# A change to a kernel

A Trainium2 kernel in raw Bass. Each change is traced through the code before it is run; then its result is given, and at the end why.

## The inputs

From the reference program:

~~~python
D_MODEL = 1024
BATCH = 1
SEQ = 256
DEPTH = 2
GRID_W = 64
CTX_LEN = 256
HEAD_DIM = 64
MIX_WIDTH = 1024
N_MOD = 9
FFN_HIDDEN = 2816
NORM_EPS = 1e-6
FOURIER_GROUPS = 4
FOURIER_WIDTH = FOURIER_GROUPS * HEAD_DIM
GLA_HEADS = 6
GLA_DK = 64
GLA_DV = 128
GLA_GATE_RANK = 16
GLA_TAU = 16.0
GLA_CHUNK = 64
CONV_GROUPS = 4
CONV_WIDTH = CONV_GROUPS * HEAD_DIM
CONV_TAPS = 3
DIFF_HEADS = 6
DIFF_DV = 2 * HEAD_DIM
Q_BLOCK = 128
ROPE_THETA = 10000.0
ROPE_AXIS_DIM = HEAD_DIM // 2
N_EVEN = (DEPTH + 1) // 2
N_ODD = DEPTH // 2
EVEN_SPLITS = (FOURIER_WIDTH, GLA_HEADS * GLA_DK, GLA_HEADS * GLA_DK, GLA_HEADS * GLA_DV, GLA_HEADS * GLA_DV, GLA_GATE_RANK, GLA_GATE_RANK)
EVEN_IN = sum(EVEN_SPLITS)
ODD_SPLITS = (CONV_WIDTH, CONV_WIDTH, CONV_WIDTH, DIFF_HEADS * 2 * HEAD_DIM, DIFF_HEADS * 2 * HEAD_DIM, DIFF_HEADS * DIFF_DV)
ODD_IN = sum(ODD_SPLITS)
N_MIXERS = 2
RET_QK_DIM = 256
RET_HEADS = D_MODEL // RET_QK_DIM
RET_V_DIM = 2 * RET_QK_DIM
RET_CHUNK = 128
def setup_inputs(seed=0):
    out = dict(first_inputs(seed))
    for name, value in second_inputs(seed + 1).items():
        if name != "x":
            out[name + "_2"] = value
    return out
def setup_inputs(seed=0):
    import zlib
    import numpy as np
    out = dict(_drawn_inputs(seed))
    spreads = {}
    factors = {'ada_b': 2.928,
     'norm_ffn1': 4.454,
     'norm_ffn2': 4.954,
     'gla_gate_b': 6.765,
     'gla_norm': 5.666,
     'conv_b': 187.438,
     'lambda_q1': 8.0,
     'lambda_k1': 8.0,
     'lambda_q2': 3.47,
     'diff_norm': 25.463,
     'rel_bias_2': 5.267}
    for name, (base, spread) in spreads.items():
        noise = np.random.default_rng([zlib.crc32(name.encode()), seed]).standard_normal(out[name].shape)
        drawn = base * np.exp(spread * noise) if base else spread * noise
        out[name] = jnp.asarray(drawn.astype(out[name].dtype))
    for name, factor in factors.items():
        out[name] = (out[name] * factor).astype(out[name].dtype)
    return out
~~~

## The kernel

This version passes the check below. Parts that the changes do not touch are left out, as marked.

~~~python
import math
from contextlib import ExitStack
import numpy as np
import concourse.bass as bass
from concourse import mybir
P = 128
F32 = mybir.dt.float32
F32R = mybir.dt.float32r
ALU = mybir.AluOpType
ACT = mybir.ActivationFunctionType
AX = mybir.AxisListType.X
D = 1024
KC = D // P
T = 256
TB = T // P
# ... lines 16 to 19 left out
EPS_LN = 1e-5
# ... lines 21 to 42 left out
XN, MID, TEMPS, WORK = 0, 32768, 90496, 106880
# ... lines 44 to 47 left out
        self.name, self.sem, self.step, self.value, self.at = name, sem, step, 0, {}
# ... lines 49 to 51 left out
    def then_inc(self, signal, *events):
        signal.value += signal.step
        for event in events:
            assert self.ins is None or signal.at[event] == signal.value, (signal.name, event)
            assert self.ins is not None or event not in signal.at, (signal.name, event)
            signal.at[event] = signal.value
        if self.ins is not None:
            self.ins.then_inc(signal.sem, signal.step)
# ... lines 60 to 65 left out
    def wait_ge(self, signal, event):
        if self.eng is None:
            return
        n = signal.at[event]
        if n > self.waited.get(signal.name, 0):
            self.eng.wait_ge(signal.sem, n)
            self.waited[signal.name] = n
    def matmul(self, out, lhsT, rhs, start, stop, loose=False):
        return Issued(self.eng and self.eng.matmul(out, lhsT, rhs, start=start, stop=stop, skip_group_check=loose))
    def transpose(self, out, in_):
        return Issued(self.eng and self.eng.transpose(out, in_, self.k.ident[:, :]))
    def activation(self, out, in_, func, scale=1.0, bias=0.0, accum=None):
        if accum is None:
            return Issued(self.eng and self.eng.activation(out, in_, func, bias=bias, scale=scale))
        return Issued(self.eng and self.eng.activation(out, in_, func, bias=bias, scale=scale, accum_out=accum))
    def tensor_tensor(self, out, a, b, op):
        return Issued(self.eng and self.eng.tensor_tensor(out, a, b, op))
# ... lines 83 to 86 left out
    def scalar_tensor_tensor(self, out, a, s, b, op0, op1):
        return Issued(self.eng and self.eng.scalar_tensor_tensor(out, a, s, b, op0, op1))
# ... lines 89 to 100 left out
    def bank(self, name, signal, event, hold=False, of=None):
        if of is not None:
            b = of[self.turns.get(of, 0) % len(of)]
            self.turns[of] = self.turns.get(of, 0) + 1
        else:
            while self.turn in self.holds:
                self.turn = (self.turn + 1) % 8
            b = self.turn
            self.turn = (b + 1) % 8
        if hold:
            self.holds.add(b)
        if b in self.used:
            self.wait_ge(*self.used[b])
        self.used[b] = (signal, event)
        self.k.bank_at[name] = b
        return self.k.psum[b]
# ... lines 117 to 128 left out
        at = (layer * MODS + part) * KC
        return self.mod_t[:, at:at + KC, :]
    def place(self, name, at, shape, dtype=F32):
        key = (name, at)
        if key not in self.placed:
            self.placed[key] = self.nc.alloc_sbuf_tensor_at(name, shape, dtype, offset=self.work + at)
        return self.placed[key]
    def out_of(self, name):
        return self.psum[self.bank_at[name]]
# ... lines 138 to 141 left out
def take(e, name, w, k0, kn, c0, cn, split=True, book=False):
# ... lines 143 to 146 left out
        u.name, u.index, u.kn, u.cn, u.split = name, len(k.stream), kn, cn, split
        u.src = w[k0 * P:(k0 + kn) * P, c0:c0 + cn].rearrange("(k p) c -> p k c", p=P)
# ... lines 149 to 187 left out
def dve_split(e, name, ahead=2):
    k = e.k
    end = min(k.units[name].turn + ahead + 1, len(k.split))
    while e.splits < end:
        u = k.split[e.splits]
        e.wait_ge(k.w_hi, u.index)
        e.tensor_tensor(u.lo_flat, u.raw_flat, u.hi_flat.bitcast(F32), ALU.subtract).then_inc(k.w_lo, u.index)
        e.splits += 1
# ... lines 196 to 202 left out
def project(e, u, c, x, n, bank, ks=range(KC), k0=0, start=True, stop=True):
    for kk in ks:
        wait_operand(e, x, kk)
        last = product3(e, bank[:, 0:n], u.hi[:, kk - k0, c:c + P], u.lo[:, kk - k0, c:c + P], x.hi[:, kk, 0:n],
                        x.lo[:, kk, 0:n], start and kk == ks[0], stop and kk == ks[-1])
    return last
def project_first(e, us, x, n, names, taken, aside={}, order=range(KC)):
# ... lines 210 to 219 left out
    for kk in order[1:]:
        if kk in aside:
            aside[kk](e)
        wait_operand(e, x, kk)
        for i in range(4):
            u, c = us[i // 2], (i % 2) * P
            last = product3(e, banks[i][:, 0:n], u.hi[:, kk, c:c + P], u.lo[:, kk, c:c + P], x.hi[:, kk, 0:n],
# ... lines 227 to 230 left out
def project_rows(e, u, x, tb, bank):
    for kk in range(KC):
        wait_operand(e, x, kk)
        last = product3(e, bank[:, 0:256], x.hi[:, kk, tb * P:(tb + 1) * P], x.lo[:, kk, tb * P:(tb + 1) * P],
# ... lines 235 to 238 left out
        bank = e.bank(names[q], *taken[q])
        project(e, u, q * P, x, n, bank).then_inc(e.k.product, names[q])
    u.last = names[1]
# ... lines 242 to 249 left out
    layer, at = divmod(i, MODS * 4)
    u = take(e, ("ada", i), k.io["ada_w"][layer], 0, KC, at * 256, 256, split=False)
    e.wait_ge(k.scalar, "cs")
    bank = e.bank(("ada", part), k.scalar, ("ada", part), hold=True) if c == 0 else k.out_of(("ada", part))
    for kk in range(KC):
        g = kk % 4
        mm = e.matmul(bank[32 * g:32 * g + 32, 0:256], k.cs[:, kk, 6 - 2 * c:38 - 2 * c], u.raw[:, kk, :], c == 0 and kk < 4,
                      c == 3 and kk >= 4, loose=True)
        if kk >= 4:
            mm.then_inc(k.product, ("ada", i, kk))
    u.last = ("ada", i, KC - 1)
# ... lines 261 to 269 left out
    bank = e.bank(("fold", part), k.vector, ("mod", part))
# ... lines 271 to 273 left out
        mm = e.matmul(bank[:, 8 * j:8 * j + 8], k.ada_rows[:, part % 2, j * P:(j + 1) * P], k.fold[:, :], True, True)
# ... lines 275 to 300 left out
    at = part * KC
# ... lines 302 to 343 left out
    for kk in range(1, KC - 1):
# ... lines 345 to 354 left out
def act_std(e, name, ncol, width, eps, stat, done):
    k = e.k
    e.wait_ge(k.product, done)
    e.activation(k.rs[:, 0:ncol], stat[:, 0:ncol], ACT.Sqrt, scale=1.0 / width,
                 bias=k.eps[:, 0:1] if eps == EPS_RMS else k.eps[:, 1:2]).then_inc(k.scalar, ("std", name))
def dve_diags(e, name, ncol):
    k = e.k
    e.wait_ge(k.scalar, ("std", name))
    e.reciprocal(k.rs2[:, 0:ncol], k.rs[:, 0:ncol]).then_inc(k.vector, ("rstd", name))
# ... lines 364 to 370 left out
def pe_keep_busy(e, n):
    k = e.k
    bank = e.bank("spare", None, None)
    del e.used[k.bank_at["spare"]]
    for _ in range(n):
        e.matmul(bank[:, 0:P], k.ident[:, :], k.ones[:, :], True, True)
def pe_rms_rows(e, nid, n, taken):
    k = e.k
    stat = e.bank(("stat", nid), k.scalar, ("std", nid))
    if e.ada_next >= ADA_STEPS:
        pe_keep_busy(e, 5)
    e.wait_ge(k.pooled, ("sum", nid, KC - 2))
    for tb in range(n // P):
        e.matmul(stat[:, tb:tb + 1], k.acc[:, tb * P:(tb + 1) * P], k.ones[:, 0:1], tb == 0, False, loose=True)
    e.wait_ge(k.scalar, ("square", nid, KC - 1))
    for tb in range(n // P):
        mm = e.matmul(stat[:, tb:tb + 1], k.sq[:, (KC - 1) % 2, tb * P:(tb + 1) * P], k.ones[:, 0:1], False, True, loose=True)
    mm.then_inc(k.product, ("stat", nid))
# ... lines 389 to 397 left out
def act_prenorm(e, nid, n, layer, part, first):
# ... lines 399 to 403 left out
    last = n // T - 1
    for kk in range(KC):
        for c in range(n // T):
# ... lines 407 to 409 left out
            done = [("part", nid, kk, c)] + [(("x", nid), "hi", kk)] * (c == last)
            ins.then_inc(k.scalar, *done)
        if kk == 1:
            act_split(e, first, ahead=1)
def dve_prenorm(e, nid, n, layer, part, gain, first):
# ... lines 415 to 420 left out
    e.scalar_tensor_tensor(k.coef[:, :, :], k.mod(layer, part + 1), 1.0, g, ALU.add, ALU.mult).then_inc(
# ... lines 422 to 425 left out
    def scaled(kk):
# ... lines 427 to 429 left out
        for c in range(n // T):
            cs = slice(c * T, (c + 1) * T)
            done = [("scaled", nid, kk, c)] + [("scaled", nid, kk)] * (c == n // T - 1)
            e.scalar_tensor_tensor(k.tmp[:, kk % 2, cs], k.hT[:, kk, cs], k.coef[:, kk, c:c + 1], rows[:, cs],
                                   ALU.mult, ALU.mult).then_inc(k.vector, *done)
    scaled(0)
    for kk in range(KC):
# ... lines 437 to 448 left out
def dve_gate(e, stage, layer, part, factor):
# ... lines 450 to 452 left out
    e.tensor_scalar(k.gate[:, :, :], k.mod(layer, part), factor, ALU.mult).then_inc(k.vector, ("gate", stage))
def dve_gated(e, stage, half, kk, name, done, n):
    k = e.k
    bank = k.out_of(name)
    e.wait_ge(k.product, done)
    e.wait_ge(k.vector, ("gate", stage))
# ... lines 459 to 462 left out
    ins.then_inc(k.vector, ("h", stage, half, kk))
NORMED_BY = {"c0": 0, "att_out": 1, "c1": 2}
def dve_residual(e, stage, half, kk, name, done, first):
    k = e.k
    bank = k.out_of(name)
    e.wait_ge(k.product, done)
    if half == first:
        if stage in NORMED_BY:
            e.wait_ge(k.pooled, ("normed", NORMED_BY[stage], kk))
        ins = e.scalar_tensor_tensor(k.hT[:, kk, 0:T], k.hT[:, kk, 0:T], ALPHA, bank[:, 0:T], ALU.mult, ALU.add)
    else:
        e.wait_ge(k.vector, ("h", stage, half - 1, kk))
        ins = e.tensor_tensor(k.hT[:, kk, 0:T], k.hT[:, kk, 0:T], bank[:, 0:T], ALU.add)
# ... lines 476 to 483 stand in the diff
                k.pooled, ("total", which, kk))
        else:
            e.tensor_copy(k.acc[:, 0:T], k.hT[:, 0, 0:T]).then_inc(k.pooled, ("total", which, 0))
# ... lines 487 to 490 left out
def out_name(f, half, m):
    return (f, "out", half, m)
def pe_ffn(e, f, w_in, w_out, x, n, between, gate):
    k, e.ada_owed = e.k, True
    for half, (j0, jn) in enumerate(HALVES):
        for j in range(j0, j0 + jn, 2):
            names = [in_name(f, j, base, q) for base in range(2) for q in range(2)]
            taken = [(k.scalar, (f, "silu", j, q)) for q in range(2)] + [(k.vector, (f, "gated", j, q)) for q in range(2)]
# ... lines 499 to 503 left out
            else:
                for base in range(2):
                    u = take(e, (f, "in", j, base), w_in, 0, KC, base * FFN + j * P, 256)
                    pe_pair(e, u, x, n, names[2 * base:2 * base + 2], taken[2 * base:2 * base + 2])
            between(e)
# ... lines 509 to 511 left out
        for c in range(KC // 2):
            names = [out_name(f, half, 2 * c + q) for q in range(2)]
            banks = [e.bank(names[q], k.vector, ("h", f, half, 2 * c + q)) for q in range(2)]
            for part in range(2):
                u = take(e, (f, "out", half, c, part), w_out, j0 + part * hk, hk, c * 256, 256)
                for q in range(2):
                    project(e, u, q * P, hid, n, banks[q], range(part * hk, part * hk + hk), part * hk, part == 0,
# ... lines 519 to 524 stand in the diff
        e.wait_ge(k.product, in_name(f, j, 0, q))
        if j:
            e.wait_ge(k.vector, (f, "gated", j - 2, q))
        e.activation(k.sg[:, q, 0:n], k.out_of(in_name(f, j, 0, q))[:, 0:n], ACT.Silu).then_inc(k.scalar, (f, "silu", j, q))
    def hid_hi(half, j0, j, q):
        hid = hidden(k, (f, half))
        e.wait_ge(k.vector, (f, "gated", j, q))
        if half:
            e.wait_ge(k.product, (out_name(f, 0, KC - 1), 1))
        e.activation(hid.hi[:, j - j0 + q, 0:n], k.tmp[:, q, 0:n], ACT.Copy).then_inc(k.scalar, (hid.tag, "hi", j - j0 + q))
    for half, (j0, jn) in enumerate(HALVES):
        for j in range(j0, j0 + jn, 2):
# ... lines 537 to 544 left out
                act_split(e, (f, "in", j, 1))
                hid_hi(half, j0, j, 0)
                hid_hi(half, j0, j, 1)
            between(e)
# ... lines 549 to 555 stand in the diff
            between(e)
def dve_ffn(e, f, n, between, gate, update):
    k, e.ada_owed = e.k, True
    def gated(half, j0, j, q):
# ... lines 560 to 562 left out
        if j == 0 and f in NORMED_BY:
            e.wait_ge(k.pooled, ("normed", NORMED_BY[f], KC - 1))
# ... lines 565 to 567 left out
        e.tensor_tensor(k.tmp[:, q, 0:n], k.out_of(in_name(f, j, 1, q))[:, 0:n], k.sg[:, q, 0:n], ALU.mult).then_inc(
            k.vector, (f, "gated", j, q))
        e.wait_ge(k.scalar, (hid.tag, "hi", j - j0 + q))
        e.tensor_tensor(hid.lo[:, j - j0 + q, 0:n], k.tmp[:, q, 0:n], hid.hi[:, j - j0 + q, 0:n].bitcast(F32),
                        ALU.subtract).then_inc(k.vector, (hid.tag, "lo", j - j0 + q))
    for half, (j0, jn) in enumerate(HALVES):
        for j in range(j0, j0 + jn, 2):
            dve_split(e, (f, "in", j, 0))
            if j:
                dve_split(e, (f, "in", j, 1))
            gated(half, j0, j, 0)
            gated(half, j0, j, 1)
            between(e)
# ... lines 581 to 586 stand in the diff
            update(e, half, 2 * c + 1, out_name(f, half, 2 * c + 1), (out_name(f, half, 2 * c + 1), 1))
            between(e)
def pe_tiles(e, s, w, cols, x, n, taken, between, aside={}, order=range(KC)):
    names = [(s, c, q) for c in cols for q in range(2)]
    us = [take(e, (s, c), w, 0, KC, c, 256) for c in cols[0:2]]
    project_first(e, us, x, n, names[0:4], [taken(i) for i in range(4)], aside, order)
    between(e)
    for a, c in enumerate(cols[2:], 2):
        u = take(e, (s, c), w, 0, KC, c, 256)
        pe_pair(e, u, x, n, names[2 * a:2 * a + 2], [taken(2 * a), taken(2 * a + 1)])
        between(e)
# ... lines 598 to 607 left out
MIX_COLS = [0, 256, 512, 768]
def pe_mix_out(e, s, w, x, n, between, aside={}):
    e.ada_owed = True
    pe_tiles(e, s, w, MIX_COLS, x, n, lambda i: (e.k.vector, ("h", s, 1, i)), between, aside)
def act_mix_out(e, s, between, after):
    e.ada_owed = True
    over_tiles(e, s, MIX_COLS, act_split, lambda i, name: after(e, 1, i), between)
def dve_mix_out(e, s, between, update):
    e.ada_owed = True
    over_tiles(e, s, MIX_COLS, dve_split, lambda i, name: update(e, 1, i, name, name), between)
def pe_deep_out(e, s, w, x, n):
    k = e.k
    for c in range(KC // 2):
        names = [(s, 256 * c, q) for q in range(2)]
        banks = [e.bank(names[q], k.vector, ("h", s, 1, 2 * c + q)) for q in range(2)]
        for k0 in (0, KC):
            u = take(e, (s, c, k0), w, k0, KC, c * 256, 256)
            for q in range(2):
# ... lines 626 to 675 stand in the diff
        if split:
            e.activation(k.x2.hi[:, kk, 0:T], k.tmp[:, kk % 2, 0:T], ACT.Identity, bias=bias).then_inc(
                k.scalar, (("ln", which), "hi", kk))
        else:
            e.activation(k.hT[:, kk, 0:T], k.tmp[:, kk % 2, 0:T], ACT.Identity, bias=bias).then_inc(
                k.scalar, ("normed", which, kk))
# ... lines 682 to 697 stand in the diff
                e.wait_ge(k.vector, (("ln", which), "lo", kk - 2))
            else:
                e.wait_ge(k.scalar, ("normed", which, kk - 2))
        e.scalar_tensor_tensor(k.tmp[:, kk % 2, 0:T], k.hT[:, kk, 0:T], gain, rows[:, 0:T], ALU.mult, ALU.mult).then_inc(
            k.vector, ("scaled", "ln", which, kk))
        if split:
# ... lines 704 to 715 stand in the diff
    return ap.rearrange("p (a b) -> p a b", b=1)
class Even:
    def __init__(self, k):
# ... lines 719 to 731 left out
        two, last = k.place("gla_att", XN, [P, 2, 2, n]), k.place("gla_st2", XN + 8192, [P, 2, 7, P])
# ... lines 733 to 746 left out
        at = 64 * (par ^ hl)
# ... lines 748 to 750 left out
EVEN_OUT, EVEN_HEADS = (0, 1, 2, 3), (4, 5, 6, 7)
FOURIER = [(c, s) for c in range(2) for s in range(2)]
def sp_even_early(e):
    k = e.k
    t = Even(k)
    e.wait_ge(k.pooled, "gw_zeros")
# ... lines 757 to 773 left out
    bank = e.bank("even_g", k.scalar, "zg")
    project(e, u, 0, x, n, bank).then_inc(k.product, "even_g")
    u.last = "even_g"
    for i, c0 in enumerate(EVEN_ROWS):
        u = take(e, ("even", c0), w, 0, KC, c0, 256)
        for tb in range(4):
            bank = e.bank(("even", c0, tb), k.vector, ("rows", c0, tb))
            project_rows(e, u, x, tb, bank).then_inc(k.product, ("even", c0, tb))
        u.last = ("even", c0, 3)
# ... lines 783 to 803 left out
        bank = e.bank(("gates", m, d), k.vector, ("biased", m, d))
# ... lines 805 to 808 left out
    bank = e.bank(("four_d", c), k.scalar, ("four_y", c))
# ... lines 810 to 813 left out
        for tb in range(2):
# ... lines 815 to 822 left out
def pe_pair_inside(e, t, m):
    k = e.k
    for d in range(2):
        bank = e.bank(("keys", m, d), k.scalar, ("ksn", m, d))
        e.wait_ge(k.vector, ("ks", m, d))
        for tb in range(4):
            mm = e.transpose(bank[:, tb * P:(tb + 1) * P], t.ks[:, m, d, tb * P:(tb + 1) * P])
        mm.then_inc(k.product, ("keys", m, d))
    for d in range(2):
        e.wait_ge(k.pooled, ("kd", m, d))
        e.wait_ge(k.vector, ("qd", m, d))
        banks = [e.bank(("inside", m, d, hl), k.vector, ("min", m, d, hl)) for hl in range(2)]
        for tb in range(4):
# ... lines 836 to 857 left out
        for tb in range(4):
# ... lines 859 to 879 left out
        bank = e.bank(("gla_turn", hd), k.vector, ("gla_y", hd), of=EVEN_HEADS)
        e.wait_ge(k.vector, ("normed", "gla", hd))
        for tb in range(4):
            mm = e.transpose(bank[:, tb * P:(tb + 1) * P], t.turned(hd)[:, tb * P:(tb + 1) * P])
        mm.then_inc(k.product, ("gla_turn", hd))
def pe_even_out(e):
# ... lines 886 to 888 left out
    taken = lambda i: (k.vector, ("h", s, 1, i), False, EVEN_OUT if i < 4 else None)
# ... lines 890 to 979 left out
        for tb in range(4):
# ... lines 981 to 998 left out
        at = c0 - 1024
        for tb in range(4):
# ... lines 1001 to 1150 left out
    bank = e.bank(("rope", tag, i), k.vector, ("rope_sin", tag, i))
# ... lines 1152 to 1183 left out
        self.sq = k.place("df_sq", MID + 48192, [P, P])
# ... lines 1185 to 1192 left out
ODD_OUT, ODD_CHUNKS = (4, 5, 6, 7), (2, 3, 4, 5, 6, 7, 0, 1)
# ... lines 1194 to 1221 left out
        bank = e.bank((s, col, j), k.scalar, ("raw", "odd", i))
        project(e, u, j * P, x, n, bank).then_inc(k.product, (s, col, j))
        u.last = (s, col, j)
# ... lines 1225 to 1228 left out
        c, tb = divmod(b, 4)
# ... lines 1230 to 1232 left out
        bank = e.bank(("odd_v", c, tb), k.vector, ("odd_v", c, tb), of=ODD_V)
# ... lines 1234 to 1257 left out
def pe_odd_out(e):
    k, s = e.k, ("mix", 1)
    e.ada_owed = True
    taken = lambda i: (k.vector, ("h", s, 1, i), False, ODD_OUT if i < 4 else None)
# ... lines 1262 to 1273 left out
    bank = e.bank(("diff_turn", i), k.scalar, ("aT", i), of=ODD_TURN)
    e.wait_ge(k.vector, ("diff_a", i))
    for kb in range(4):
        mm = e.transpose(bank[:, kb * P:(kb + 1) * P], t.e[:, i % t.NS, 0, kb * P:(kb + 1) * P])
# ... lines 1278 to 1281 left out
    g, at = divmod(i, 4)
    bank = e.bank(("diff_o", g), k.vector, ("diff_normed", 4 * g + 3), of=ODD_SUM) if at == 0 else k.out_of(("diff_o", g))
# ... lines 1284 to 1286 left out
        mm = e.matmul(bank[:, at * P:(at + 1) * P], t.aT[:, i % t.NS, kb, :], t.v[:, kb, hd * P:(hd + 1) * P], kb == 0, kb == 3)
# ... lines 1288 to 1290 left out
    bank = e.bank(("diff_f", g), k.vector, (("mix", 1), "lo", 3 + 2 * g), of=ODD_SCORES)
    for i in range(4 * g, 4 * g + 4):
        e.wait_ge(k.vector, ("diff_normed", i))
        mm = e.transpose(bank[:, (i % 4) * P:(i % 4 + 1) * P], t.o[:, i, :])
# ... lines 1295 to 1309 left out
        bank = k.out_of((*name, j))
# ... lines 1311 to 1377 left out
def dve_odd(e):
# ... lines 1379 to 1397 left out
    def spread(g):
# ... lines 1399 to 1404 left out
    def normed(g):
        js = slice(4 * g, 4 * g + 4)
        e.wait_ge(k.scalar, ("diff_std", g))
        e.reciprocal(t.norm[:, 2, js], t.norm[:, 1, js]).then_inc(k.vector, ("diff_rstd", g))
        e.wait_ge(k.vector, ("diff_rstd", g))
        e.tensor_tensor(t.norm[:, 2, js], t.norm[:, 2, js], t.sc[:, js, 6], ALU.mult).then_inc(k.vector, ("diff_scale", g))
        e.wait_ge(k.vector, ("diff_scale", g))
        for i in range(4 * g, 4 * g + 4):
            e.tensor_scalar(t.o[:, i, :], k.out_of(("diff_o", g))[:, (i % 4) * P:(i % 4 + 1) * P], t.norm[:, 2, i:i + 1],
                            ALU.mult).then_inc(k.vector, ("diff_normed", i))
# ... lines 1415 to 1422 left out
        c, tb = divmod(b, 4)
# ... lines 1424 to 1498 left out
class Retention:
# ... lines 1500 to 1510 left out
        self.S = k.place("rt_S", XN + 16384, [P, RET_HEADS, 384])
        self.y = k.place("rt_y", XN + 22528, [P, 2, TB, RET_DV])
        self.sq = k.place("rt_sq", XN + 30720, [P, RET_DV])
        self.out = Operand("ret", k.place("rt_hi", MID, [P, 16, T], F32R), k.place("rt_lo", MID + 32768, [P, 16, T], F32R))
        self.dst = [(self.q if m < 8 else self.k)[:, m % 8, :] for m in range(16)]
    def sums(self, hd, tb=None):
        return self.sc[:, hd, 0, :] if tb is None else self.sc[:, hd, 0, tb:tb + 1]
    def neg_mean(self, hd, tb=None):
        return self.sc[:, hd, 1, :] if tb is None else self.sc[:, hd, 1, tb:tb + 1]
    def spread(self, hd, tb=None):
        return self.sc[:, hd, 2, :] if tb is None else self.sc[:, hd, 2, tb:tb + 1]
    def rstd(self, hd, tb=None):
# ... lines 1523 to 1549 left out
        for tb in range(TB):
            bank = e.bank(("ret_v", c, tb), k.vector, ("ret_v", c, tb))
            project_rows(e, u, x, tb, bank).then_inc(k.product, ("ret_v", c, tb))
        u.last = ("ret_v", c, 1)
# ... lines 1554 to 1567 left out
    bank = e.bank(("ret_s", hd), k.vector, ("ret_S", hd))
    e.wait_ge(k.vector, ("turned", "ret", 15))
    for jb, (i0, i1, at) in enumerate(((0, T, 0), (P, T, T))):
# ... lines 1571 to 1579 left out
    bank = e.bank(("ret_o", hd, 0), k.scalar, ("ret_y", hd, 0))
    e.matmul(bank[:, :], t.S[:, hd, 0:P], t.v[:, 0, vs], True, True).then_inc(k.product, ("ret_o", hd, 0))
    bank = e.bank(("ret_o", hd, 1), k.scalar, ("ret_y", hd, 1))
# ... lines 1583 to 1587 left out
        bank = e.bank(("ret_t", hd, i), k.vector, ("ret_gated", hd, i))
# ... lines 1589 to 1604 left out
        for tb in range(TB):
# ... lines 1606 to 1612 left out
        for tb in range(TB):
# ... lines 1614 to 1618 left out
        e.activation(t.rstd(hd), t.spread(hd), ACT.Sqrt, scale=1.0 / RET_DV, bias=k.eps[:, 1:2]).then_inc(
            k.scalar, ("ret_std", hd))
# ... lines 1621 to 1662 left out
        for tb in range(TB):
# ... lines 1664 to 1689 left out
        for tb in range(TB):
# ... lines 1691 to 1732 left out
        at = (2 if r == 0 else 0) + h
        return self.sc[:, p, at:at + 1]
    def den(self, p, r, h=None):
        at = 6 if r == 0 else 4
        return self.sc[:, p, at:at + 2] if h is None else self.sc[:, p, at + h:at + h + 1]
    def inv(self, p, r, h=None):
        at = 10 if r == 0 else 8
# ... lines 1740 to 1747 left out
    at = 3 * (s // 2) + 2 * (s % 2)
    return ATT_V[at:at + 2 - s % 2] if s < Dilated.PAIRS else []
def sp_bias_tables(e):
    k = e.k
    t = Dilated(k)
    e.wait_ge(k.product, (out_name("c0", 1, KC - 1), 1))
# ... lines 1754 to 1761 left out
def sp_bias_windows(p):
    def issue(e):
# ... lines 1764 to 1766 left out
        e.wait_ge(k.pooled, ("normed", 1, KC - 1))
# ... lines 1768 to 1772 left out
def pe_dilated(e, x):
# ... lines 1774 to 1790 left out
    def values_unit(u):
        j, g = u
        unit = take(e, ("att_v", j, g), w, 0, KC, 6144 + 1024 * g + 256 * j, 256)
        bank = e.bank(("att_v", j, g), k.vector, ("att_v", j, g), of=ATT_SUM)
        for tb in range(TB):
            last = project_rows(e, unit, x, tb, bank[:, 256 * tb:256 * tb + 256])
        last.then_inc(k.product, ("att_v", j, g))
        unit.last = ("att_v", j, g)
    for s in range(t.PAIRS):
# ... lines 1800 to 1808 left out
        if s:
            pe_att_turn1(e, t, s - 1, 2)
        if len(units) > 1:
# ... lines 1812 to 1817 stand in the diff
    def last_but_one(e):
        pe_att_values(e, t, t.PAIRS - 2)
        for r in range(3):
# ... lines 1821 to 1827 stand in the diff
    banks = [[e.bank(("att_s", p, h, i), k.vector, ("att_sum", p, h, i), of=ATT_SCORES) for h in range(2)] for i in range(2)]
    e.wait_ge(k.scalar, ("att", 1, 23))
    for g in range(3):
# ... lines 1831 to 1845 left out
def pe_att_turn1(e, t, p, r):
    k = e.k
    bank = e.bank(("att_t", p, r), k.scalar, ("pT", p, r), of=ATT_TURN)
    for i in range(2):
        h, g = divmod(2 * r + i, 3)
        e.wait_ge(k.pooled, ("att_p", p, 1, h))
# ... lines 1852 to 1854 left out
def pe_att_turn0(e, t, p):
    k = e.k
    for h in range(2):
        bank = e.bank(("att_t", p, 3 + h), k.scalar, ("pT", p, 3 + h), of=ATT_TURN)
        e.wait_ge(k.pooled, ("att_p", p, 0, h))
# ... lines 1860 to 1864 left out
    bank = e.bank(("att_o", p), k.vector, ("att", "lo", p), of=ATT_SUM)
# ... lines 1866 to 1876 left out
def act_dilated(e):
    k = e.k
    t = Dilated(k)
    def out(part):
        def copy(i, name):
# ... lines 1882 to 1884 left out
            e.activation((t.k if part else t.q)[:, i, :], k.out_of(name)[:, 0:T], ACT.Copy).then_inc(
# ... lines 1886 to 1892 left out
    def turned(p, r):
        bank = k.out_of(("att_t", p, r))
# ... lines 1895 to 1897 left out
        if r < 3:
            e.activation(t.pT[:, 2 * r:2 * r + 2, 1:3, :], bank[:, :].rearrange("p (a b c) -> p a b c", a=2, b=2),
                         ACT.Copy).then_inc(k.scalar, ("pT", p, r))
        else:
            at = 3 * (r - 3)
            e.activation(t.pT[:, at:at + 3, 0, :], bank[:, 0:3 * P].rearrange("p (a b) -> p a b", a=3), ACT.Copy).then_inc(
# ... lines 1904 to 1906 left out
    for s in range(t.PAIRS + 2):
# ... lines 1908 to 1914 left out
        if s >= 2:
# ... lines 1916 to 1918 left out
            e.activation(t.out.hi[:, s - 2, :], k.out_of(("att_o", s - 2))[:, 0:T], ACT.Copy).then_inc(
# ... lines 1920 to 1930 left out
def dve_dilated(e):
# ... lines 1932 to 1935 left out
    for g in range(3):
        e.wait_ge(k.product, ("bias_rows", g))
        e.tensor_tensor(t.wide[:, g, :], k.out_of(("bias_rows", g))[0:16, 0:384], t.mk[:, g, :], ALU.add).then_inc(
            k.vector, ("bias_rows", g))
    over_tiles(e, ("att", 1), att_cols(1), dve_split, lambda i, name: None, lambda e: None)
    def values(u):
        j, g = u
        e.wait_ge(k.product, ("att_v", j, g))
        e.wait_ge(k.pooled, ("normed", 1, KC - 1))
        if j >= 2:
            e.wait_ge(k.product, ("att_o", 2 * j - 3))
        e.tensor_copy(t.v[:, j % 2, :, g, :], k.out_of(("att_v", j, g))[:, :].rearrange("p (b c) -> p b c", b=TB)).then_inc(
# ... lines 1948 to 2014 left out
def pe_start(e, x):
# ... lines 2016 to 2022 left out
    stat = e.bank(("stat", 0), k.scalar, ("std", 0))
    e.wait_ge(k.vector, ("first_sum", KC - 1))
    for tb in range(n // P):
        mm = e.matmul(stat[:, tb:tb + 1], k.acc[:, tb * P:(tb + 1) * P], k.ones[:, 0:1], True, True)
# ... lines 2027 to 2030 left out
        bank = e.bank(("start", c), k.scalar, ("start", c))
        e.wait_ge(k.scalar, "cs")
        for at, i in enumerate((4 + c, c)):
# ... lines 2034 to 2042 left out
        bank = e.bank(("start_fold", c), k.vector, ("first_mod", c))
# ... lines 2044 to 2049 left out
    taken = [(k.scalar, ("a0", "silu", 0, q)) for q in range(2)] + [(k.vector, ("a0", "gated", 0, q)) for q in range(2)]
    def products(kk, tiles):
        wait_operand(e, x, kk)
        for i in tiles:
            u, c = us[i // 2], (i % 2) * P
            last = product3(e, banks[i][:, 0:n], u.hi[:, kk, c:c + P], u.lo[:, kk, c:c + P], x.hi[:, kk, 0:n],
# ... lines 2056 to 2075 left out
def act_start(e):
    k, n = e.k, 2 * T
    for kk in range(KC):
# ... lines 2079 to 2082 left out
        e.activation(out, k.hT[:, kk, 0:n], ACT.Square).then_inc(k.scalar, ("square", 0, kk))
# ... lines 2084 to 2086 left out
    for c in range(4):
# ... lines 2088 to 2090 left out
        e.activation(k.ada_rows[:, c % 2, :], k.out_of(("start", c))[:, 0:256], ACT.Copy).then_inc(k.scalar, ("start", c))
        e.wait_ge(k.vector, ("first_mod", c))
        for kk in range(2 * c, 2 * c + 2):
# ... lines 2094 to 2099 left out
def dve_start(e):
    k, n = e.k, 2 * T
    for kk in range(1, KC):
# ... lines 2103 to 2105 left out
        e.tensor_tensor(k.acc[:, 0:n], k.acc[:, 0:n], k.sq[:, kk % 2, 0:n], ALU.add).then_inc(k.vector, ("first_sum", kk))
    dve_diags(e, 0, n // P)
    dve_split(e, START[0], ahead=0)
    dve_split(e, START[1], ahead=0)
# ... lines 2110 to 2117 left out
    for c in range(4):
# ... lines 2119 to 2121 left out
        for part in (1, 0):
            bias = k.small("ada_b", part * KC + 2 * c, part * KC + 2 * c + 2).rearrange("p (k o) -> p k o", o=1)
            e.tensor_tensor(k.mod(0, part)[:, chunks, :], sums[:, :, 1 - part, :], bias.broadcast_to([P, 2, 2]), ALU.add).then_inc(
# ... lines 2125 to 2127 left out
        e.scalar_tensor_tensor(k.coef[:, chunks, :], k.mod(0, 1)[:, chunks, :], 1.0, gain, ALU.add, ALU.mult).then_inc(
# ... lines 2129 to 2132 left out
        for kk in range(2 * c, 2 * c + 2):
# ... lines 2134 to 2143 left out
def pe_program(e):
    k, io = e.k, e.k.io
    e.wait_ge(k.load("ident"), "ident")
    e.wait_ge(k.load("small"), "small")
    e.wait_ge(k.pooled, "one")
# ... lines 2149 to 2174 left out
def act_program(e):
    k = e.k
    e.wait_ge(k.load("small"), "small")
    e.wait_ge(k.pooled, "cs_zeros")
    e.activation(k.cs[:, :, 6:8], k.small("cond").rearrange("p (k c) -> p k c", c=2), ACT.Silu).then_inc(k.scalar, "cs")
    for l, n2 in ((0, 2 * T), (1, T)):
# ... lines 2181 to 2194 left out
        act_mix_out(e, ("mix", l), act_ada_step, after(("mix", l), nid + 2, n2, 1))
        act_prenorm(e, nid + 2, n2, l, 6, (f"b{l}", "in", 0, 0))
        act_ffn(e, f"b{l}", n2, act_ada_step, lambda e: act_ada_until(e, l, 8), after(f"b{l}", nid + 3, n2, 1))
    act_std(e, 6, TB, D, EPS_RMS, k.out_of(("stat", 6)), ("stat", 6))
    for kk in range(KC):
        e.wait_ge(k.vector, ("final_norm", kk))
        e.activation(k.x2.hi[:, kk, :], k.hT[:, kk, 0:T], ACT.Copy).then_inc(k.scalar, (("x", 6), "hi", kk))
    act_retention(e)
    act_deep_out(e, "ret_out")
# ... lines 2204 to 2210 stand in the diff
def dve_program(e):
    k = e.k
    e.wait_ge(k.load("small"), "small")
    e.wait_ge(k.load("ident"), "ident")
    for l, n2 in ((0, 2 * T), (1, T)):
        def gated(stage, n):
            return lambda e, half, kk, name, done: dve_gated(e, stage, half, kk, name, done, n)
# ... lines 2218 to 2228 left out
    dve_diags(e, 6, TB)
    e.wait_ge(k.product, ("row", e.diags - 1))
    for kk in range(KC):
        e.scalar_tensor_tensor(k.hT[:, kk, 0:T], k.hT[:, kk, 0:T], k.small("final_norm", kk, kk + 1),
                               k.out_of(("rows", 6))[:, 0:T], ALU.mult, ALU.mult).then_inc(k.vector, ("final_norm", kk))
        e.wait_ge(k.scalar, (("x", 6), "hi", kk))
        e.tensor_tensor(k.x2.lo[:, kk, :], k.hT[:, kk, 0:T], k.x2.hi[:, kk, :].bitcast(F32), ALU.subtract).then_inc(
            k.vector, (("x", 6), "lo", kk))
    def residual(stage, first):
# ... lines 2238 to 2247 stand in the diff
def pool_program(e):
    k = e.k
    e.memset(k.cs[:, :, :], 0.0).then_inc(k.pooled, "cs_zeros")
    e.memset(k.ones[:, :], 1.0)
    e.memset(k.eps[:, 0:1], EPS_RMS)
    e.memset(k.eps[:, 1:2], EPS_LN)
    e.memset(k.one[:, :], 1.0).then_inc(k.pooled, "one")
# ... lines 2255 to 2264 left out
    e.memset(k.mean, 1.0 / D).then_inc(k.pooled, "mean")
    pool_sum(e, "ret_out", 0)
    for which, stage in ((0, "c0"), (1, "att_out"), (2, "c1")):
        pool_layer_norm(e, which)
# ... lines 2269 to 2274 stand in the diff
    for i in range(4):
        e.dma_start(k.hT[:, 2 * i:2 * i + 2, :], io["hT"][:, 2 * i:2 * i + 2, :]).then_inc(k.load(f"hT{i}"), "hT")
    e.dma_start(k.ident[:, :], io["ident"]).then_inc(k.load("ident"), "ident")
    e.dma_start(k.fold[:, :], io["fold"]).then_inc(k.load("fold"), "fold")
    for i in range(len(k.stream) + 16):
        for at, others in k.others:
# ... lines 2281 to 2284 left out
    for kk in range(0, KC, 2):
        e.wait_ge(k.scalar, ("normed", 3, kk + 1))
        e.dma_start(io["out"][:, kk:kk + 2, :], k.hT[:, kk:kk + 2, 0:T]).then_inc(k.load("out"), ("out", kk))
    e.wait_ge(k.load("out"), ("out", KC - 2))
def build(nc, io):
    with ExitStack() as ctx:
# ... lines 2291 to 2297 left out
        k.ones, k.eps, k.one = sb("ones", [P, P]), sb("eps", [P, 2]), sb("one", [P, 1])
        k.cs, k.fold, k.mod_t = sb("cs", [P, KC, 38]), sb("fold", [P, 8]), sb("mod", [P, 2 * MODS * KC, 2])
        k.mean = k.cs[:, :, :].rearrange("p k c -> p (k c)")[:, 0:P]
        k.coef, k.gate, k.rs, k.rs2 = sb("coef", [P, KC, 2]), sb("gate", [P, KC, 2]), sb("rs", [P, 24]), sb("rs2", [P, 24])
# ... lines 2302 to 2305 left out
        assert k.work + WORK <= nc.sbuf_top
        k.placed = {}
        k.psum = [ctx.enter_context(nc.psum_tensor(f"bank{i}", [P, 512], F32)) for i in range(8)]
# ... lines 2309 to 2315 stand in the diff
        k.product = Signal("product", sem("s_product"))
        k.scalar, k.w_hi = Signal("scalar", sem("s_scalar")), Signal("w_hi", sem("s_w_hi"))
        k.vector, k.w_lo = Signal("vector", sem("s_vector")), Signal("w_lo", sem("s_w_lo"))
        k.pooled = Signal("pooled", sem("s_pooled"))
# ... lines 2320 to 2322 left out
        k.stream, k.split, k.units, k.others = [], [], {}, []
# ... lines 2324 to 2454 left out
~~~

## The check

Each version is built for the chip and then run in the instruction-level simulator with its race detector on. The run must end, and the outputs must be finite and agree with the reference within bounds. A version can fail by a data race, a semaphore race, a deadlock, NaN or inf, wrong values, a read of memory that it has not written, or a refusal by the build. The simulator fills memory that was never written with NaN and refuses most reads of bytes that still belong to an earlier tile. The race detector takes semaphore waits and drains, with what follows from them, as order. Queue order serves between TensorE's matmuls and transposes, except in the row-tile case below; on another engine it does not order a compute instruction's write after an earlier compute instruction's read, whatever the distance. It also counts as data races, when nothing orders them, two engines on one PSUM bank and 32-partition quadrant, reads included; two matmuls from different row tiles of one tiling mode into one bank and quadrant; and two Pool instructions in which different Q7 cores both read or both write the same 16 partitions, the cores being counted from each operand's start partition. A wait on an engine's compute instruction covers its earlier compute instructions. Most reads of SBUF or PSUM bytes last written under another tensor's name are refused, padding included.

## Change 1, to the kernel above

~~~diff
--- before.py
+++ after.py
@@ -476,8 +476,10 @@
     ins.then_inc(k.vector, ("h", stage, half, kk))
 def pool_sum(e, stage, which):
     k = e.k
-    for kk in range(KC - 1):
+    for kk in range(KC - 2):
         e.wait_ge(k.vector, ("h", stage, 1, kk))
+        if kk == SHIFT_CHUNKS:
+            e.wait_ge(k.product, ("shift", which))
         if kk:
             e.wait_ge(k.pooled, ("total", which, kk - 1))
             e.tensor_tensor(k.acc[:, 0:T], k.acc[:, 0:T], k.hT[:, kk, 0:T], ALU.add).then_inc(
@@ -519,6 +521,8 @@
                             part == 1).then_inc(k.product, (names[q], part))
                 u.last = (names[1], part)
             between(e)
+            if half and c == 2 and f in LN_STAGES:
+                pe_ln_shift(e, f)
 def act_ffn(e, f, n, between, gate, after):
     k, e.ada_owed = e.k, True
     def silu(j, q):
@@ -549,7 +553,12 @@
         if half == 0:
             gate(e)
         for c in range(KC // 2):
+            norm_next = half and c == 3 and f in LN_STAGES
+            if norm_next:
+                act_ln_shift(e, f)
             act_split(e, (f, "out", half, c, 0))
+            if norm_next:
+                act_ln_squares(e, f)
             act_split(e, (f, "out", half, c, 1))
             after(e, half, 2 * c)
             after(e, half, 2 * c + 1)
@@ -581,6 +590,15 @@
         if half == 0:
             gate(e)
         for c in range(KC // 2):
+            if half and c == 3 and f in LN_STAGES:
+                dve_ln_shifted(e, f)
+                dve_split(e, (f, "out", half, c, 0))
+                dve_ln_six(e, f)
+                for kk in (KC - 2, KC - 1):
+                    update(e, half, kk, out_name(f, half, kk), (out_name(f, half, kk), 1))
+                    dve_ln_last(e, f, kk)
+                dve_split(e, (f, "out", half, c, 1))
+                continue
             dve_split(e, (f, "out", half, c, 0))
             dve_split(e, (f, "out", half, c, 1))
             update(e, half, 2 * c, out_name(f, half, 2 * c), (out_name(f, half, 2 * c), 1))
@@ -626,50 +644,111 @@
                 project(e, u, q * P, x, n, banks[q], range(k0, k0 + KC), k0, k0 == 0, k0 == KC).then_inc(
                     k.product, (names[q], k0))
             u.last = (names[1], k0)
+        if c == 2:
+            pe_ln_shift(e, s)
 def act_deep_out(e, s):
     for c in range(KC // 2):
+        if c == 3:
+            act_ln_shift(e, s)
         act_split(e, (s, c, 0))
+        if c == 3:
+            act_ln_squares(e, s)
         act_split(e, (s, c, KC))
 def dve_deep_out(e, s, update):
     for c in range(KC // 2):
+        if c == 3:
+            dve_ln_shifted(e, s)
         dve_split(e, (s, c, 0))
+        if c == 3:
+            dve_ln_six(e, s)
         dve_split(e, (s, c, KC))
         for q in range(2):
             update(e, 1, 2 * c + q, (s, 256 * c, q), ((s, 256 * c, q), KC))
+            if c == 3:
+                dve_ln_last(e, s, 2 * c + q)
 LN_STAGES = ("ret_out", "c0", "att_out", "c1")
+SHIFT_CHUNKS = 4
+def ln_shifted(k, kk):
+    return k.tmp[:, 1, kk % 2 * T:kk % 2 * T + T]
+def pe_ln_shift(e, stage):
+    k, which = e.k, LN_STAGES.index(stage)
+    bank = e.bank(("shift", which), k.scalar, ("shift", which))
+    e.wait_ge(k.pooled, ("total", which, SHIFT_CHUNKS - 1))
+    e.wait_ge(k.pooled, "mean")
+    e.matmul(bank[:, 0:T], k.mean, k.acc[:, 0:T], True, True).then_inc(k.product, ("shift", which))
+def act_ln_shift(e, stage):
+    k, which = e.k, LN_STAGES.index(stage)
+    e.wait_ge(k.product, ("shift", which))
+    e.activation(k.ln_shift, k.out_of(("shift", which))[:, 0:T], ACT.Copy, scale=KC / SHIFT_CHUNKS).then_inc(
+        k.scalar, ("shift", which))
+def act_ln_squares(e, stage):
+    k, which = e.k, LN_STAGES.index(stage)
+    for kk in range(0, KC - 2, 2):
+        e.wait_ge(k.vector, ("shifted", which, kk + 1))
+        out = k.sq[:, kk // 2, :] if kk < 4 else k.tmp[:, 0, :]
+        e.activation(out, k.tmp[:, kk // 2 % 2, :], ACT.Square).then_inc(k.scalar, ("spread", which, kk + 1))
+def dve_ln_shifted(e, stage):
+    k, which = e.k, LN_STAGES.index(stage)
+    e.wait_ge(k.scalar, ("shift", which))
+    shift = k.ln_shift.rearrange("p (o n) -> p o n", o=1).broadcast_to([P, 2, T])
+    for kk in range(0, KC - 2, 2):
+        if kk == 4:
+            e.wait_ge(k.scalar, ("spread", which, 1))
+        e.wait_ge(k.vector, ("h", stage, 1, kk + 1))
+        e.tensor_tensor(k.tmp[:, kk // 2 % 2, :].rearrange("p (k n) -> p k n", k=2), k.hT[:, kk:kk + 2, 0:T], shift,
+                        ALU.subtract).then_inc(k.vector, ("shifted", which, kk + 1))
+def dve_ln_six(e, stage):
+    k, which = e.k, LN_STAGES.index(stage)
+    for i, more in enumerate((k.sq[:, 1, :], k.tmp[:, 0, :])):
+        e.wait_ge(k.scalar, ("spread", which, 2 * i + 3))
+        if i:
+            e.wait_ge(k.vector, ("four", which))
+        e.tensor_tensor(k.sq[:, 0, :], k.sq[:, 0, :], more, ALU.add).then_inc(k.vector, ("six" if i else "four", which))
+def dve_ln_last(e, stage, kk):
+    k, which = e.k, LN_STAGES.index(stage)
+    if kk == KC - 2:
+        e.wait_ge(k.scalar, ("spread", which, 3))
+    e.wait_ge(k.vector, ("h", stage, 1, kk))
+    e.tensor_tensor(ln_shifted(k, kk), k.hT[:, kk, 0:T], k.ln_shift, ALU.subtract).then_inc(
+        k.vector, ("shifted", which, kk))
 def pe_layer_norm(e, which):
-    k = e.k
-    bank = e.bank(("mean", which), k.vector, ("centred", which, KC - 2))
+    k, stage = e.k, LN_STAGES[which]
+    mean = e.bank(("mean", which), k.scalar, ("mean", which))
     stat = e.bank(("ln_stat", which), k.scalar, ("std", ("ln", which)))
     rows = e.bank(("ln_rows", which), k.vector, ("scaled", "ln", which, KC - 1), hold=True)
-    e.wait_ge(k.pooled, ("total", which, KC - 2))
-    e.wait_ge(k.pooled, "mean")
-    e.matmul(bank[:, 0:T], k.mean, k.acc[:, 0:T], True, False)
-    e.wait_ge(k.vector, ("h", LN_STAGES[which], 1, KC - 1))
-    e.matmul(bank[:, 0:T], k.mean, k.hT[:, KC - 1, 0:T], False, True).then_inc(k.product, ("mean", which))
-    pe_keep_busy(e, 6)
-    for kk in range(0, KC, 2):
+    def column(src, first=False, last=False):
+        for tb in range(TB):
+            mm = e.matmul(stat[:, tb:tb + 1], src[:, tb * P:(tb + 1) * P], k.ones[:, 0:1], first and tb == 0, last, loose=True)
+        return mm
+    e.wait_ge(k.vector, ("six", which))
+    column(k.sq[:, 0, 0:T], first=True)
+    column(k.sq[:, 0, T:2 * T])
+    e.wait_ge(k.pooled, ("total", which, KC - 3))
+    e.matmul(mean[:, 0:T], k.mean, k.acc[:, 0:T], True, False)
+    for kk in (KC - 2, KC - 1):
+        e.wait_ge(k.vector, ("h", stage, 1, kk))
+        mm = e.matmul(mean[:, 0:T], k.mean, k.hT[:, kk, 0:T], False, kk == KC - 1)
+    mm.then_inc(k.product, ("mean", which))
+    for kk in (KC - 2, KC - 1):
         e.wait_ge(k.scalar, ("spread", which, kk))
-        for j in range(2):
-            for tb in range(TB):
-                at = j * T + tb * P
-                mm = e.matmul(stat[:, tb:tb + 1], k.sq[:, kk // 2 % 2, at:at + P], k.ones[:, 0:1], kk + j + tb == 0, kk + j == KC - 1,
-                              loose=True)
-        mm.then_inc(k.product, ("var", which, kk))
-    pe_keep_busy(e, 6)
+        column(ln_shifted(k, kk))
+    e.wait_ge(k.vector, ("off2", which))
+    column(k.ln_off, last=True).then_inc(k.product, ("var", which))
+    pe_keep_busy(e, 4)
     pe_rows(e, TB, [rows[:, tb * P:(tb + 1) * P] for tb in range(TB)])
     if which < 3:
         pe_keep_busy(e, 6)
     e.release(("ln_rows", which))
 def act_layer_norm(e, which, split=True):
     k = e.k
-    for kk in range(0, KC, 2):
-        e.wait_ge(k.vector, ("centred", which, kk))
-        if kk >= 4:
-            e.wait_ge(k.product, ("var", which, kk - 4))
-        e.activation(k.sq[:, kk // 2 % 2, :].rearrange("p (k n) -> p k n", k=2), k.hT[:, kk:kk + 2, 0:T],
-                     ACT.Square).then_inc(k.scalar, ("spread", which, kk))
-    act_std(e, ("ln", which), TB, D, EPS_LN, k.out_of(("ln_stat", which)), ("var", which, KC - 2))
+    for kk in (KC - 2, KC - 1):
+        e.wait_ge(k.vector, ("shifted", which, kk))
+        e.activation(ln_shifted(k, kk), ln_shifted(k, kk), ACT.Square).then_inc(k.scalar, ("spread", which, kk))
+        if kk == KC - 2:
+            e.activation(k.rs[:, 0:1], k.eps[:, 0:1], ACT.Sqrt)
+    e.wait_ge(k.product, ("mean", which))
+    e.activation(k.ln_mean, k.out_of(("mean", which))[:, 0:T], ACT.Copy).then_inc(k.scalar, ("mean", which))
+    act_std(e, ("ln", which), TB, D, EPS_LN, k.out_of(("ln_stat", which)), ("var", which))
     for kk in range(KC):
         bias = k.small("ln_bias", which * KC + kk, which * KC + kk + 1)
         e.wait_ge(k.vector, ("scaled", "ln", which, kk))
@@ -682,16 +761,16 @@
 def dve_layer_norm(e, which, split=True):
     k = e.k
     e.wait_ge(k.product, ("mean", which))
-    mean = k.out_of(("mean", which))[:, 0:T].rearrange("p (o n) -> p o n", o=1).broadcast_to([P, 2, T])
-    for kk in range(0, KC, 2):
-        e.tensor_tensor(k.hT[:, kk:kk + 2, 0:T], k.hT[:, kk:kk + 2, 0:T], mean, ALU.subtract).then_inc(
-            k.vector, ("centred", which, kk))
+    e.tensor_tensor(k.ln_shift, k.out_of(("mean", which))[:, 0:T], k.ln_shift, ALU.subtract).then_inc(k.vector, ("off", which))
+    e.wait_ge(k.vector, ("off", which))
+    e.scalar_tensor_tensor(k.ln_off, k.ln_shift, -D / P, k.ln_shift, ALU.mult, ALU.mult).then_inc(k.vector, ("off2", which))
     dve_diags(e, ("ln", which), TB)
     e.wait_ge(k.product, ("row", e.diags - 1))
     rows = k.out_of(("ln_rows", which))
     for kk in range(KC):
         gain = k.small("ln_gain", which * KC + kk, which * KC + kk + 1)
         bias = k.small("ln_bias", which * KC + kk, which * KC + kk + 1)
+        e.wait_ge(k.pooled, ("centred", which, kk))
         if kk >= 2:
             if split:
                 e.wait_ge(k.pooled, ("normed", which, kk - 2))
@@ -704,12 +783,22 @@
             e.wait_ge(k.scalar, (("ln", which), "hi", kk))
             e.scalar_tensor_tensor(k.x2.lo[:, kk, 0:T], k.tmp[:, kk % 2, 0:T], bias, k.x2.hi[:, kk, 0:T].bitcast(F32),
                                    ALU.add, ALU.subtract).then_inc(k.vector, (("ln", which), "lo", kk))
-def pool_layer_norm(e, which):
-    k = e.k
-    for kk in range(KC):
+def pool_layer_norm(e, which, split=True):
+    k = e.k
+    def normed(kk):
         e.wait_ge(k.vector, ("scaled", "ln", which, kk))
         e.tensor_scalar(k.hT[:, kk, 0:T], k.tmp[:, kk % 2, 0:T], k.small("ln_bias", which * KC + kk, which * KC + kk + 1),
                         ALU.add).then_inc(k.pooled, ("normed", which, kk))
+    e.wait_ge(k.scalar, ("mean", which))
+    e.wait_ge(k.vector, ("shifted", which, KC - 1))
+    for kk in range(KC):
+        if split and kk >= 3:
+            normed(kk - 3)
+        e.tensor_tensor(k.hT[:, kk, 0:T], k.hT[:, kk, 0:T], k.ln_mean, ALU.subtract).then_inc(
+            k.pooled, ("centred", which, kk))
+    if split:
+        for kk in range(KC - 3, KC):
+            normed(kk)
 def by_chunk(ap):
     return ap.rearrange("p (c i) -> p c i", i=GLA_CHUNK)
 def columns(ap):
@@ -1812,6 +1901,13 @@
             values_unit(units[1])
         if s:
             pe_att_turn0(e, t, s - 1)
+def after_third(act):
+    calls = []
+    def between(e):
+        calls.append(1)
+        if len(calls) == 2:
+            act(e, "att_out")
+    return between
 def pe_att_out(e):
     k = e.k
     t = Dilated(k)
@@ -1821,7 +1917,7 @@
             pe_att_turn1(e, t, t.PAIRS - 1, r)
         pe_att_turn0(e, t, t.PAIRS - 1)
     taken = lambda i: (k.vector, ("h", "att_out", 1, i), False, ATT_SCORES if i < 4 else None)
-    pe_tiles(e, "att_out", k.io["attn_w_out"], MIX_COLS, t.out, T, taken, lambda e: None,
+    pe_tiles(e, "att_out", k.io["attn_w_out"], MIX_COLS, t.out, T, taken, after_third(pe_ln_shift),
              {5: last_but_one, 6: lambda e: pe_att_values(e, t, t.PAIRS - 1)})
 def pe_att_scores1(e, t, p):
     k = e.k
@@ -2204,7 +2300,8 @@
     for l in range(2):
         if l:
             act_dilated(e)
-            act_mix_out(e, "att_out", lambda e: None, lambda e, half, kk: None)
+            act_mix_out(e, "att_out", after_third(act_ln_shift), lambda e, half, kk: None)
+            act_ln_squares(e, "att_out")
         act_layer_norm(e, 2 * l)
         act_ffn(e, f"c{l}", T, lambda e: None, lambda e: None, lambda e, half, kk: None)
         act_layer_norm(e, 2 * l + 1, split=l == 0)
@@ -2238,10 +2335,16 @@
         return lambda e, half, kk, name, done: dve_residual(e, stage, half, kk, name, done, first)
     dve_retention(e)
     dve_deep_out(e, "ret_out", residual("ret_out", 1))
+    def att_residual(e, half, kk, name, done):
+        residual("att_out", 1)(e, half, kk, name, done)
+        if kk == KC - 2:
+            dve_ln_six(e, "att_out")
+        if kk >= KC - 2:
+            dve_ln_last(e, "att_out", kk)
     for l in range(2):
         if l:
             dve_dilated(e)
-            dve_mix_out(e, "att_out", lambda e: None, residual("att_out", 1))
+            dve_mix_out(e, "att_out", after_third(dve_ln_shifted), att_residual)
         dve_layer_norm(e, 2 * l)
         dve_ffn(e, f"c{l}", T, lambda e: None, lambda e: None, residual(f"c{l}", 0))
         dve_layer_norm(e, 2 * l + 1, split=l == 0)
@@ -2269,6 +2372,7 @@
         if which == 1:
             pool_dilated(e)
         pool_sum(e, stage, which + 1)
+    pool_layer_norm(e, 3, split=False)
 def sp_program(e):
     k, io = e.k, e.k.io
     e.dma_start(k.small_t[:, :], io["small"]).then_inc(k.load("small"), "small")
@@ -2309,7 +2413,9 @@
         k.acc = k.place("acc", TEMPS, [P, 2 * T])
         k.sq = k.place("sq", TEMPS + 2048, [P, 2, 2 * T])
         k.tmp = k.place("tmp", TEMPS + 6144, [P, 2, 2 * T])
-        k.sg = k.sq2 = k.place("sg", TEMPS + 10240, [P, 2, 2 * T])
+        k.sg = k.place("sg", TEMPS + 10240, [P, 2, 2 * T])
+        k.ln_shift, k.ln_mean = (k.sg[:, 0, i * T:i * T + T] for i in range(2))
+        k.ln_off = k.sg[:, 1, 0:T]
         k.ada_rows = k.place("ada_rows", TEMPS + 14336, [P, 2, 256])
         k.x2 = Operand(None, k.place("x2_hi", XN, [P, KC, T], F32R), k.place("x2_lo", XN + 8192, [P, KC, T], F32R))
         k.x = Operand(None, k.place("x_hi", XN, [P, KC, 2 * T], F32R), k.place("x_lo", XN + 16384, [P, KC, 2 * T], F32R))
~~~

### Trace

**Step 1. The hunks in order.**
- `pool_sum`: six chunks into `acc` instead of seven; a wait on product ("shift", which) before chunk 4.
- `pe_ffn`: `pe_ln_shift` after c == 2 of half 1.
- `act_ffn`, `dve_ffn`: shift, squares and last-chunk work at c == 3.
- Deep-out trio: the same for "ret_out".
- New helpers: use `tmp`, `sq`, `sg` parts, a "shift" bank, events shift/shifted/spread/four/six.
- `pe_layer_norm`: columns from `sq[:, 0]`, `tmp[:, 1]`, `ln_off`; "mean" bank freed by scalar ("mean", which).
- `act_layer_norm`: squares chunks 6 and 7, a dummy Sqrt into `rs[:, 0:1]`, a copy of the mean bank to `ln_mean`.
- `dve_layer_norm`: `off` and `off2`; centring moves away.
- `pool_layer_norm`: centres `hT`, with `normed` three behind; called for which = 3 too.
- `after_third`, `pe_att_out`, `act_program`, `dve_program`: hook att_out.
- Allocation: `sq2` name dropped; `ln_shift`, `ln_mean`, `ln_off` are views of `sg`.

**Step 2. `pool_sum` and the shift.** Trips kk = 0..5. At 0 `acc` is a copy, at 1..3 it adds, and at 4 it first waits for product ("shift", which). `pe_ln_shift` waits for total 3 and reads `acc`. Can Pool overwrite `acc` under that read? The wait at kk == SHIFT_CHUNKS closes it. Total 3 needs only h 3, from c == 1, so there is no cycle. The matmul gives sum4/1024, and the scale 8/4 makes it the mean of four chunks. Later steps subtract whatever shift was used, so its exact value does not matter.

**Step 3. Does the DVE–ACT exchange deadlock?** ACT order at c == 3: shift copy, `act_split(.., 0)`, squares. DVE order: wait for scalar shift, subtract chunks 0–1 into `tmp[:, 0]`, 2–3 into `tmp[:, 1]`, then wait for spread 1 before reusing `tmp[:, 0]` for 4–5. Spread 1 follows `act_split`, which may wait for PE on a reused slot; those lines are left out. PE needs `w_lo` of the two c == 3 units. With ahead=2, `dve_split` of the last c == 2 unit has already reached `turn + 2`, covering both. In `dve_ffn` the second split moves behind the updates, but the earlier call covers that unit as well. No cycle shows in the printed lines.

**Step 4. Overwriting `tmp`, `sq`, `sg`.** The first write, `ln_shift`, waits for product shift, which follows total 3, which follows h 3. DVE then waits for scalar shift, so the earlier work on all four engines is behind it. Chunks 4–5 are squared in place in `tmp[:, 0]`, element for element. `dve_ln_six` waits for spread 3, spread 5 and "four". `dve_ln_last` for chunk 6 waits for spread 3 before writing `tmp[:, 1, 0:256]`; chunk 7 uses 256:512. Every byte is written before it is read. The next `silu` write of `sg` needs an input product, hence the norm's `x2`, hence `scaled`, which waited for ("centred", which, kk). That protects `ln_mean` too. Whether an omitted line still names `sq2` cannot be seen.

**Step 5. The arithmetic.** `sq[:, 0]` holds squares of six chunks in two halves, and both are columned. Chunks 6 and 7 come from `tmp[:, 1]`. `ln_off` is −1024/128 · off² = −8·off², summed over 128 partitions to −D·off². The total is D times the variance. The `stat` bank's first matmul alone has start True; column 1 then finds its bit clear and overwrites, as the Trainium skill states for `first_mm` clearing a bank's bits. The mean is six chunks from `acc` plus `hT` 6 and 7, stopping at 7.

**Step 6. The dummy Sqrt.** It writes `rs[:, 0:1]` unsignalled. The chunk-7 square follows it and signals spread 7; PE waits for that, and `act_std` waits for ("var", which). The second write to `rs` is ordered.

**Step 7. Pool centring.** Pool read `hT` 0..5 in its sums and now writes them. It waits for scalar mean, behind product mean, for which PE waited on total 5; that also covers PE's reads of `hT` 6 and 7. Shifted 7 covers DVE's reads. Order: c0 c1 c2 n0 c3 n1 ... c7 n5 n6 n7. `scaled(k)` needs c_k and n_(k−2); before c6, n3 needs s3, which needs c3 and n1, both already issued. No cycle. For which = 3 there is no `normed`, and the call is issued once after the loop.

**Step 8. Who reads the "mean" bank?** PE signals `mm.then_inc(k.product, ("mean", which))`. In `act_layer_norm`:
`e.wait_ge(k.product, ("mean", which))`
`e.activation(k.ln_mean, k.out_of(("mean", which))[:, 0:T], ACT.Copy)`
In `dve_layer_norm`:
`e.wait_ge(k.product, ("mean", which))`
`e.tensor_tensor(k.ln_shift, k.out_of(("mean", which))[:, 0:T], k.ln_shift, ALU.subtract)`
Both read the same PSUM bank, all 128 partitions, columns 0..255. Is one made to wait for the other? ACT's earlier vector wait is shifted 7, which precedes DVE's "off" subtraction. ACT waits for neither "off" nor "off2" before its copy; only `act_std`, through "var", follows `off2`, and that comes after the copy. On DVE, the scalar waits before the subtraction are shift, spread 1, 3 and 5 and whatever the splits use, all of which precede ACT's mean copy. Scalar ("mean", which) is awaited by Pool and by the bank's next owner, not by DVE here. The first later scalar wait on DVE is the "std" one in `dve_diags`, too late.

So the same PE increment releases both reads and nothing orders them. The check counts two engines on one bank and quadrant, reads included. The Trainium skill on PSUM likewise reports ScalarE-read against VectorE-read on one bank and quadrant raising a collision. In the removed code DVE alone read this bank, so the pair is new.

**Step 9. Other banks.** The "shift" bank is read by ACT alone, `ln_stat` by ACT alone and `ln_rows` by DVE alone. The fault in step 8 stands by itself, at which = 0 first and in all four norms.

**Step 10. Weighing.** The printed waits show no deadlock, no unwritten read and no wrong formula. The unordered ACT and DVE reads of the mean bank exist on every schedule and are met in the first layer norm after "ret_out". The forecast is that the race detector will report a PSUM bank conflict there.

Verdict before the run: it fails with a data race (chance of passing: 4 in 100).

### Result

The version failed with a data race.

~~~text
PsumBankConflict: PSUM bank conflict (core 0): Activation READ(bank6) and the earlier DVE READ(bank6) both use PSUM bank 6, partitions 0-31, and nothing orders them: the earlier instruction is DVE instruction #1190 and engine Activation is only synchronized with DVE instructions through #1189.
Prior Instruction I-24695 : DVE TensorTensor wait:S[s_product]>=940 out=[dt.float32@sg_52_set:[[1024, 128], [1, 256]]] in=[dt.float32@bank6_set:[[512, 128], [1, 256]], dt.float32@sg_52_set:[[1024, 128], [1, 256]]] op=AluOpType.subtract  update:S[s_vector]++1
Current Instruction I-21480 : ACT Activation wait:S[s_product]>=940 out=[dt.float32@sg_52_set+256:[[1024, 128], [1, 256]]] in=[dt.float32@bank6_set:[[512, 128], [1, 256]], 0, 1, 0] func=ActivationFunctionType.Copy  update:S[s_scalar]++1
~~~

## Trying a fix

Step 8 of the trace found this. The current instruction, Activation I-21480, is the copy to `k.ln_mean`; the earlier one, DVE I-24695 (#1190), is "off". Both wait for `s_product` 940 and read bank6. Activation's knowledge ends at #1189, shifted 7. DVE needs the copy's result instead.

~~~diff
--- before.py
+++ after.py
@@ -761,6 +761,6 @@
 def dve_layer_norm(e, which, split=True):
     k = e.k
-    e.wait_ge(k.product, ("mean", which))
-    e.tensor_tensor(k.ln_shift, k.out_of(("mean", which))[:, 0:T], k.ln_shift, ALU.subtract).then_inc(k.vector, ("off", which))
+    e.wait_ge(k.scalar, ("mean", which))
+    e.tensor_tensor(k.ln_shift, k.ln_mean, k.ln_shift, ALU.subtract).then_inc(k.vector, ("off", which))
     e.wait_ge(k.vector, ("off", which))
     e.scalar_tensor_tensor(k.ln_off, k.ln_shift, -D / P, k.ln_shift, ALU.mult, ALU.mult).then_inc(k.vector, ("off2", which))
~~~

ACT becomes the mean bank's only reader, matching its scalar release. DVE takes the same fp32 values from `ln_mean`. ACT waits for shifted 7 before copying, so the new wait also orders DVE's in-place write of `ln_shift` after its chunk-7 read. The copy needs neither "off" nor "off2", hence no cycle. Later norms, especially att_out with its left-out `over_tiles`, were not reached and hold the remaining risk. Chance of passing: 83 in 100.

The patched version passed the check.

The run confirms that the patched version builds and passes in the simulator; it was not run on a chip. The patch cures the fault: DVE's read of the mean bank is gone. It gives up the chance for "off" to run beside ACT's chunk-7 square and mean copy. Making ACT wait for ("off", which) before its copy would order the two reads of the bank as well, but it would leave DVE's in-place write of `ln_shift` in "off" without a wait behind the chunk-7 subtraction that reads it.

## Why change 1 failed

The deciding rule is in the check: two engines on one PSUM bank and quadrant conflict, reads included. Before the change DVE alone read this bank, and its release on vector ("centred", which, KC - 2) followed that engine's reads.

A chip is exposed too. The Trainium skill's PSUM page measured ScalarE-read against VectorE-read on one bank and quadrant raising `PSUM_COLLISION`, mostly with wrong data, when the streams overlapped. This kernel on a chip: not run.

The trace in hindsight. The forecast before the first run was right, and step 8 decided it.

Step 3 rested partly on left-out lines for slot waits, and step 4 left open whether an omitted line still names `sq2`. The patched version changes only one wait and one operand of the subtraction and keeps both places, so its build and run settle those doubts for the simulator. Step 9's "in all four norms" follows from the shared code; the message shows one pair and does not print which norm. Step 9's "stands by itself" overlooks a second unordered pair. In change 1, "off" writes `ln_shift` after the chunk-7 subtraction on DVE has read it. Its wait for product ("mean", which) reaches back only to ("h", stage, 1, KC - 1), which comes before that subtraction. By the check's rule, DVE's queue order does not order a write after an earlier read. The message does not report this pair. The patch's wait for scalar ("mean", which) orders it too, because ACT's copy comes after its wait for shifted 7.

To carry over. When a change gives a PSUM bank a second reader on another engine, check that waits order one read after the other, directly or through another engine, or let one engine alone read the bank; a shared wait on the matmul that filled the bank orders neither read against the other.
